# A change to a kernel

A Trainium2 kernel in Tile. Each change is traced through the code before it is run; then its result is given, and at the end why.

## The inputs

From the reference program:

~~~python
D_MODEL = 1024
BATCH = 1
SEQ = 1024
DEPTH = 1
CTX_LEN = 256
GRID_W = 64
MLA_HEADS = 8
NOPE_DIM = 64
ROPE_DIM = 32
V_DIM = 64
QK_DIM = NOPE_DIM + ROPE_DIM
Q_LORA = 256
KV_LORA = 128
MLA_WIDTH = MLA_HEADS * V_DIM
F_GROUPS = 4
F_GROUP_DIM = 128
F_WIDTH = F_GROUPS * F_GROUP_DIM
D_MIX = MLA_WIDTH + F_WIDTH
IN_SPLITS = (Q_LORA, KV_LORA, ROPE_DIM, MLA_WIDTH, F_WIDTH, F_WIDTH)
D_IN = sum(IN_SPLITS)
ROPE_BASE = 10000.0
Q_BLOCK = 128
LN_EPS = 1e-6
DEEPNORM_ALPHA = (2.0 * DEPTH) ** 0.25
DEEPNORM_BETA = (8.0 * DEPTH) ** -0.25
kernel_name = "hybrid_mla_fnet_prefix_block"
_drawn_inputs = setup_inputs
def setup_inputs(seed: int = 0) -> dict:
    key = jax.random.key(seed)
    ks = jax.random.split(key, 20)
    f32 = jnp.float32
    nrm = lambda k, shape, s: jax.random.normal(k, shape, f32) * s
    return {
        "x": nrm(ks[0], (BATCH, SEQ, D_MODEL), 1.0),
        "c": nrm(ks[1], (BATCH, D_MODEL), 1.0),
        "ctx": nrm(ks[2], (BATCH, CTX_LEN, D_MODEL), 1.0),
        "c_ctx": nrm(ks[3], (D_MODEL,), 1.0),
        "w_ada": nrm(ks[4], (DEPTH, D_MODEL, 3 * D_MODEL), 0.5 * D_MODEL ** -0.5),
        "b_ada": nrm(ks[5], (DEPTH, 3 * D_MODEL), 0.02),
        "w_in": nrm(ks[6], (DEPTH, D_MODEL, D_IN), D_MODEL ** -0.5),
        "b_in": nrm(ks[7], (DEPTH, D_IN), 0.02),
        "q_norm_g": 1.0 + nrm(ks[8], (DEPTH, Q_LORA), 0.02),
        "w_q_up": nrm(ks[9], (DEPTH, Q_LORA, MLA_HEADS * QK_DIM), Q_LORA ** -0.5),
        "kv_norm_g": 1.0 + nrm(ks[10], (DEPTH, KV_LORA), 0.02),
        "w_kv_up": nrm(ks[11], (DEPTH, KV_LORA, MLA_HEADS * (NOPE_DIM + V_DIM)), KV_LORA ** -0.5),
        "w_fourier": nrm(ks[12], (DEPTH, F_WIDTH, F_WIDTH), F_WIDTH ** -0.5),
        "b_fourier": nrm(ks[13], (DEPTH, F_WIDTH), 0.02),
        "w_out": nrm(ks[14], (DEPTH, D_MIX, D_MODEL), DEEPNORM_BETA * D_MIX ** -0.5),
        "b_out": nrm(ks[15], (DEPTH, D_MODEL), 0.02),
        "post_ln_g": 1.0 + nrm(ks[16], (DEPTH, D_MODEL), 0.02),
        "post_ln_b": nrm(ks[17], (DEPTH, D_MODEL), 0.02),
    }
def setup_inputs(seed=0):
    import zlib
    import numpy as np
    out = dict(_drawn_inputs(seed))
    spreads = {}
    factors = {'ctx': 8.0,
     'c_ctx': 8.0,
     'b_ada': 8.0,
     'b_in': 8.0,
     'q_norm_g': 8.0,
     'w_q_up': 8.0,
     'kv_norm_g': 8.0,
     'w_kv_up': 3.114,
     'b_fourier': 64.0,
     'b_out': 22.193,
     'post_ln_g': 7.963,
     'post_ln_b': 8.226}
    for name, (base, spread) in spreads.items():
        noise = np.random.default_rng([zlib.crc32(name.encode()), seed]).standard_normal(out[name].shape)
        drawn = base * np.exp(spread * noise) if base else spread * noise
        out[name] = __import__('jax').numpy.asarray(drawn.astype(out[name].dtype))
    for name, factor in factors.items():
        out[name] = (out[name] * factor).astype(out[name].dtype)
    return out
~~~

## The kernel

This version passes the check below. Parts that the changes do not touch are left out, as marked.

~~~python
import math
from contextlib import ExitStack
import numpy as np
import concourse.bass as bass
import concourse.tile as tile
from concourse import mybir
from concourse.masks import make_identity
from concourse._compat import with_exitstack
F32 = mybir.dt.float32
F32R = mybir.dt.float32r
F16 = mybir.dt.float16
I32 = mybir.dt.int32
# ... lines 13 to 16 left out
PSUM = bass.MemoryType.PSUM
P = 128
D = 1024
T = 1024
TC = 256
HEADS = 8
QK = 96
EPS = 1e-6
ALPHA = 2.0 ** 0.25
SCALE = 1.0 / math.sqrt(QK)
NU4 = int('30')
# ... lines 28 to 44 stand in the diff
LO_LAST = LO_CUTS
INSIDE = (((4, 18, 20), (5, 22, 23), (6, 26, 26), (7, 28, 29)), ((0, 30, 31), (1, 31, 32)))
NHI = int('8')
EB = int('3')
FT = eval("{'k': [0, 0, 1], 'q': [1, 2], 'r': 4, 'p': [5, 5], 'v': [11, 14, 15, 16, 17], 'g': 18}")
ETB = int('3')
LAG = int('2')
EHB = int('3')
BP = False
BQ = {"0": False, "1": True, "v": "v"}['0']
BV = False
BACC = {'dynamic_dma_scratch_size': int('1024')}
LIFT = 15.0 * math.log(2.0)
@with_exitstack
def tile_hybrid_block(ctx: ExitStack, tc: tile.TileContext, a, out, dbg=None):
    nc = tc.nc
    const = ctx.enter_context(tc.tile_pool(name="const", bufs=1))
    big = ctx.enter_context(tc.tile_pool(name="big", bufs=NU4))
    small = ctx.enter_context(tc.tile_pool(name="small", bufs=2))
    def u4(shape, dt, name):
        return big.tile(shape, dt, tag="u4", name=name)
    def u5(shape, dt, name):
        return pools["e"].tile(shape, dt, tag="E", name=name, bufs=EB)
    pools = {}
    def tr(name):
        return pools["tr"].tile([P, 512], F32, tag="tr", name=name)
    def split(hi, lo, src, eng=None):
        nc.gpsimd.tensor_scalar(out=hi, in0=src, scalar1=1.0, scalar2=0.0, op0=ALU.mult, op1=ALU.add)
        (eng or nc.vector).tensor_tensor(out=lo, in0=src, in1=hi.bitcast(F32), op=ALU.subtract)
    rest = []
    def hi_v(hi, lo, src):
        nc.vector.tensor_scalar(out=hi, in0=src, scalar1=1.0, scalar2=0.0, op0=ALU.mult, op1=ALU.add)
        rest.append((hi, lo, src))
    def lo_v():
        hi, lo, src = rest.pop()
        nc.vector.tensor_tensor(out=lo, in0=src, in1=hi.bitcast(F32), op=ALU.subtract)
    def value(hi):
        return hi.bitcast(F32) if hi.dtype == F32R else hi
    def split_ps(hi, lo, ps, scale=None):
        if scale is None:
# ... lines 85 to 90 left out
    def rsqrt(y, v, n):
        hv = small.tile([P, n], F32, tag="rs_v", name="rs_v")
        t = small.tile([P, n], F32, tag="rs_t", name="rs_t")
        nc.scalar.activation(out=t, in_=v, func=AF.Sqrt, bias=eps)
        nc.vector.tensor_scalar(out=hv, in0=v, scalar1=EPS, scalar2=-0.5, op0=ALU.add, op1=ALU.mult)
# ... lines 96 to 101 left out
        nc.vector.scalar_tensor_tensor(out=y, in0=t, scalar=1.5, in1=y, op0=ALU.add, op1=ALU.mult)
    def ln_stats(mv, xt):
        st = small.tile([P, 2, 6], F32, tag="bn", name="bn")
# ... lines 105 to 107 left out
    def dump(name, ap):
        if dbg is not None and name in dbg:
            nc.sync.dma_start(out=dbg[name], in_=ap)
    def mm3(ps, pairs, start=True):
        n = len(pairs)
        for i, (sh, sl, mh, ml) in enumerate(pairs):
            nc.tensor.matmul(ps, lhsT=sh, rhs=mh, start=(start and i == 0), stop=False)
            nc.tensor.matmul(ps, lhsT=sh, rhs=ml, start=False, stop=False)
            nc.tensor.matmul(ps, lhsT=sl, rhs=mh, start=False, stop=(i == n - 1))
    cols = const.tile([P, 51], F32, name="cols")
    nc.sync.dma_start(out=cols, in_=a["cols"])
    cc, bada, bfm, qg, kg, bfo = (cols[:, c0:c1] for c0, c1 in ((0, 16), (16, 32), (32, 44), (44, 46), (46, 47), (47, 51)))
    lift = const.tile([P, 1], F32, name="lift")
    nc.vector.memset(lift, LIFT)
# ... lines 122 to 126 left out
    nc.vector.tensor_tensor(out=sel4[:, 0:2], in0=ident[:, 0:2], in1=ident[:, 32:34], op=ALU.add)
    nc.vector.tensor_tensor(out=sel4[:, 2:4], in0=ident[:, 64:66], in1=ident[:, 96:98], op=ALU.add)
    tr_ctx, ps_ctx, start_ctx = ExitStack(), ExitStack(), ExitStack()
    pools["tr"] = tr_ctx.enter_context(tc.tile_pool(name="ps_tr", bufs=3, space=PSUM, reuse_waits="tile"))
    pools["mm"] = ps_ctx.enter_context(tc.tile_pool(name="ps_mm", bufs=5, space=PSUM, reuse_waits="tile"))
# ... lines 132 to 135 left out
    def i4(shape, name):
        return init.tile(shape, F32, tag="i4", name=name)
# ... lines 138 to 144 left out
    class WBlock:
# ... lines 146 to 154 left out
        def split(self, kh, act=False, k0=0, k1=4):
            if k0 == 0:
                self.parts = (u4([P, 4, 256], F32R, f"wh{self.col}_{kh}"),
                              u4([P, 4, 256], F32R, f"wl{self.col}_{kh}"))
            hi, lo = self.parts
            (split_ps if act else split)(hi[:, k0:k1], lo[:, k0:k1], self.raw[kh][:, k0:k1])
            for k in range(k0, k1):
                self.hi[4 * kh + k] = hi[:, k, :]
                self.lo[4 * kh + k] = lo[:, k, :]
    class WPack:
# ... lines 165 to 167 left out
        def load(self, kh, i):
            raw = self.raw[kh, i] = u4([P, 4, 256], F32, f"wr{kh}{i}")
            for k in range(4):
                b0, b1 = max(0, 4 * i - 3 * k), min(3, 4 * i + 4 - 3 * k)
                if b0 < b1:
                    p0 = 3 * k + b0 - 4 * i
                    nc.sync.dma_start(out=raw[:, p0:p0 + b1 - b0, :].rearrange("p b c -> p (b c)"),
                                      in_=w_in[:, 4 * kh + k, self.col + 256 * b0:self.col + 256 * b1])
        def split(self, kh, i, how=None, p0=0, p1=4):
            if p0 == 0:
                self.parts = (u4([P, 4, 256], F32R, f"wh{kh}{i}"), u4([P, 4, 256], F32R, f"wl{kh}{i}"))
            hi, lo = self.parts
            (how or split)(hi[:, p0:p1], lo[:, p0:p1], self.raw[kh, i][:, p0:p1])
            for p in range(p0, p1):
                k, b = divmod(4 * i + p, 3)
                self.blocks[b].hi[4 * kh + k] = hi[:, p, :]
                self.blocks[b].lo[4 * kh + k] = lo[:, p, :]
    mod = const.tile([P, 8, 4], F32, name="mod")
    w_mod = a["w_ada"].rearrange("(k p) (s c) -> p k s c", p=P, s=3)
    GROUPS = [(i,) for i in range(8)]
    ada, ada_ps, ada_rows = {}, {}, {}
    def load_group(g):
        n = P * len(GROUPS[g])
        kk = 512 // n
        c0 = P * GROUPS[g][0]
        for k0 in range(0, 8, kk):
            w = i4([P, kk, 2, n], f"wada{g}_{k0}")
            for j in range(2):
                nc.sync.dma_start(out=w[:, :, j], in_=w_mod[:, k0:k0 + kk, j, c0:c0 + n])
            for i in range(kk):
                ada[g, k0 + i] = w[:, i]
    def ada_mms(g):
        n = P * len(GROUPS[g])
        ps = ada_ps[g] = tr(f"ada{g}")
# ... lines 202 to 206 left out
        row = small.tile([P, 256], F32, tag="h", name="row", bufs=4)
        nc.scalar.activation(out=row[:, 0:n], in_=ps[:, 0:n], func=AF.Copy)
        ada_rows[g] = row
    def ada_out(g):
# ... lines 211 to 216 left out
        nc.vector.tensor_tensor(out=mod[:, dts, 0:2], in0=pv[:, :, 0:2],
                                in1=bada[:, d0:d0 + m].unsqueeze(2).to_broadcast([P, m, 2]), op=ALU.add)
        nc.vector.scalar_tensor_tensor(out=mod[:, dts, 2:4], in0=pv[:, :, 2:4], scalar=1.0,
                                       in1=bada[:, 8 + d0:8 + d0 + m].unsqueeze(2).to_broadcast([P, m, 2]),
                                       op0=ALU.add, op1=ALU.add)
    def norm_factors(tiles, which, mv=None):
        n = len(tiles)
        if mv is None:
            mv = small.tile([P, n, 2], F32, tag="mv", name=f"mv_{which}")
            for i, t in enumerate(tiles):
                ln_stats(mv[:, i, :], t)
        nm = small.tile([P, n], F32, tag="nm", name=f"nm_{which}")
        nc.vector.tensor_scalar_mul(nm, mv[:, :, 0], -1.0)
        rs = small.tile([P, n], F32, tag="rs", name=f"rs_{which}")
# ... lines 231 to 234 left out
    def layer_norm_apply(tiles, factors, engines=("v",), cs=slice(0, D)):
        nm, rs = factors
        for i, t in enumerate(tiles):
            eng = {"v": nc.vector, "g": nc.gpsimd}[engines[i % len(engines)]]
            eng.tensor_scalar(out=t[:, cs], in0=t[:, cs], scalar1=nm[:, i:i + 1], scalar2=rs[:, i:i + 1],
                              op0=ALU.add, op1=ALU.mult)
    def modulate(tiles, dt, which, hi, lo):
        n = len(tiles) * P
        pt = tr(f"h{which}_{dt}")
        for i, t in enumerate(tiles):
            nc.tensor.transpose(pt[:, i * P:(i + 1) * P], t[:, dt * P:(dt + 1) * P], ident)
        h = small.tile([P, 512], F32, tag="h", name="h", bufs=4)
        nc.scalar.activation(out=h[:, :n], in_=pt[:, :n], func=AF.Identity,
                             scale=mod[:, dt, 2 + which:3 + which], bias=mod[:, dt, which:which + 1])
        split(hi, lo, h[:, :n])
# ... lines 250 to 254 left out
    def fm_mms(ps, w, m, half, ks, parts=range(3)):
        cs = slice(m * P, (m + 1) * P)
        for k in ks:
            h = hT[k, half]
            for p in parts:
                nc.tensor.matmul(ps, lhsT=(w.hi, w.lo, w.hi)[p][k][:, cs], rhs=h[:, p // 2],
                                 start=(k == 0 and p == 0), stop=(k == 7 and p == 2))
    fps, xps, xnT = {}, {}, {}
    def x_tr(half, dt, ts=range(4)):
        if ts[0] == 0:
            xps[half, dt] = tr(f"x{half}_{dt}")
# ... lines 266 to 268 left out
    def x_out(half, dt):
        if (half, dt // 2) not in xnT:
            shape, name = [P, 2, 512], f"xnT{half}{dt // 2}"
            xnT[half, dt // 2] = i4(shape, name) if half else u4(shape, F32, name)
# ... lines 273 to 276 left out
    def h_tile(half, dt):
# ... lines 278 to 282 left out
        h = small.tile([P, 512], F32, tag="h", name="h", bufs=4)
        nc.scalar.activation(out=hh[:, 0], in_=xt, func=AF.Identity, scale=sc, bias=sh)
        nc.gpsimd.tensor_scalar(out=h, in0=xt, scalar1=sc, scalar2=sh, op0=ALU.mult, op1=ALU.add)
        nc.vector.tensor_tensor(out=hh[:, 1], in0=h, in1=hh[:, 0].bitcast(F32), op=ALU.subtract)
    def h_first(half, dt):
        hh = hT[dt, half] = u4([P, 2, 512], F32R, f"h{half}{dt}")
        xt, sc, sh = xps[half, dt], mod[:, dt, 2:3], mod[:, dt, 0:1]
        h = small.tile([P, 512], F32, tag="h", name="h", bufs=4)
        nc.scalar.activation(out=hh[:, 0], in_=xt, func=AF.Identity, scale=sc, bias=sh)
        nc.vector.tensor_scalar(out=h, in0=xt, scalar1=sc, scalar2=sh, op0=ALU.mult, op1=ALU.add)
        nc.vector.tensor_tensor(out=hh[:, 1], in0=h, in1=hh[:, 0].bitcast(F32), op=ALU.subtract)
    def fin(half, dt, gs, parts=range(3)):
        for g in gs:
            if dt == 0 and 0 in parts:
                name = f"fin{g}_{half}"
                fps[g, half] = mm(name) if g < 5 else tr(name)
            fm_mms(fps[g, half], wf[g // 2], g % 2, half, (dt,), parts)
    uh, upm, gf, gm = [], [], [], []
    def fin_out(half, g):
        ps, hs, bias = fps[g, half], slice(512 * half, 512 * half + 512), bfm[:, 4 + g:5 + g]
        if g < 4 and half == 0:
            if g % 2 == 0:
                uh.append(u4([P, 2, 512], F32, f"uh{g}"))
            nc.scalar.activation(out=uh[g // 2][:, g % 2], in_=ps, func=AF.Identity, bias=bias)
        elif g < 4:
            u, u0 = u4([P, 2, 512], F32, f"upm{g}"), uh[g // 2][:, g % 2]
            nc.vector.scalar_tensor_tensor(out=u[:, 0], in0=ps, scalar=bias, in1=u0, op0=ALU.add, op1=ALU.add)
            nc.vector.scalar_tensor_tensor(out=u[:, 1], in0=u0, scalar=bias, in1=ps, op0=ALU.subtract, op1=ALU.subtract)
            upm.append(u)
        else:
            if half == 0:
                gf.append(u4([P, T], F32, f"gt8{g - 4}"))
            nc.scalar.activation(out=gf[g - 4][:, hs], in_=ps, func=AF.Silu, bias=bias)
# ... lines 316 to 323 left out
    def gate_mms(cs):
        ps = tr(f"gate{cs[0]}")
        for c in cs:
            for j in range(4):
                k = 2 * c + j % 2
                nc.tensor.matmul(ps[32 * j:32 * j + 32, :], lhsT=sc32[:, k, :],
                                 rhs=w_gate[k][:, 512 * (j // 2):512 * (j // 2) + 512], start=(c == cs[0]),
                                 stop=(c == cs[-1]), tile_position=(0, 32 * j))
        nc.vector.tensor_tensor(out=gpart, in0=ps, in1=gpart, op=ALU.add)
    def gate_sums():
        t = small.tile([P, 512], F32, tag="h", name="gsum", bufs=4)
        for r in (0, 64):
            nc.sync.dma_start(out=t[r:r + 1, :], in_=gpart[r + 32:r + 33, :])
        for r in (0, 64):
            nc.vector.tensor_tensor(out=gpart[r:r + 1, :], in0=gpart[r:r + 1, :], in1=t[r:r + 1, :], op=ALU.add)
            nc.sync.dma_start(out=gsum[r // 64:r // 64 + 1, :], in_=gpart[r:r + 1, :])
    def gate_part(b, half):
        base, col, j = GATES[b]
        hs = slice(512 * half, 512 * half + 512)
        for m in range(2):
# ... lines 344 to 348 left out
            dst = gm[i] if base == 0 else gf[i]
            nc.scalar.activation(out=dst[:, hs], in_=ps, func=AF.Silu, bias=bfm[:, base + i:base + i + 1])
# ... lines 351 to 354 left out
    with tc.manual_schedule(engines={ET.PE, ET.SP, ET.DVE, ET.Pool}):
# ... lines 356 to 367 left out
        factors = norm_factors(x_t[0:4], "x0")
# ... lines 369 to 375 left out
        wpack.split(0, 0, hi_v, 0, 3)
# ... lines 377 to 381 left out
        for p in range(3):
# ... lines 383 to 385 left out
            if p == 1:
                ada_out(1)
                h_tile(0, 1)
                wpack.split(0, 0, split_ps, 3, 4)
                wpack.split(0, 1, split_ps)
        xT(0, 2)
        mv1 = small.tile([P, 4, 2], F32, tag="mv", name="mv_x1")
        for dt in range(1, 8):
            if dt < 7:
                ada_mms(dt + 1)
                fin(0, dt, (0, 1, 2))
                if dt == 6:
                    factors = norm_factors(x_t[4:8], "x1", mv1)
# ... lines 399 to 402 left out
                if dt + 1 < 6:
                    wpack.split((dt + 1) // 3, (dt + 1) % 3, split_ps if dt < 2 else split)
# ... lines 405 to 418 left out
        for dt in range(7):
# ... lines 420 to 431 left out
            if dt == 5:
                gw[1].split(0)
# ... lines 434 to 480 left out
    def rope(dst, src, cos, sin, n, eng):
        t2 = small.tile([P, n, 32], F32, tag=f"rope{n}", name="rope", bufs=2 if n == 2 else 3)
        eng.tensor_tensor(out=dst, in0=src, in1=cos, op=ALU.mult)
        for hf in range(2):
            o, s = slice(16 * hf, 16 * hf + 16), slice(16 - 16 * hf, 32 - 16 * hf)
            eng.tensor_tensor(out=t2[:, :, o], in0=src[:, :, s], in1=sin[:, :, o], op=ALU.mult)
        nc.gpsimd.tensor_tensor(out=dst, in0=dst, in1=t2, op=ALU.add)
# ... lines 488 to 491 left out
    def token_tile(t):
        ps = mm(f"tm{t}")
        if t < 8:
            sl = slice(t % 4 * P, (t % 4 + 1) * P)
            mm3(ps[:, 0:416], [(hT[k, t // 4][:, 0, sl], hT[k, t // 4][:, 1, sl], wt_hi[k], wt_lo[k]) for k in range(8)])
            nc.vector.tensor_tensor(out=pt_(t), in0=ps[:, 0:416], in1=btm, op=ALU.add)
        else:
            sl = slice((t - 8) * P, (t - 7) * P)
            mm3(ps[:, 0:256], [(hc_hi[k // 4][:, k % 4, sl], hc_lo[k // 4][:, k % 4, sl],
                                wt_hi[k][:, 160:416], wt_lo[k][:, 160:416]) for k in range(8)])
            nc.vector.tensor_tensor(out=pt_(t)[:, 160:416], in0=ps[:, 0:256], in1=btm[:, 160:416], op=ALU.add)
        sq = small.tile([P, 512], F32, tag="h", name="sq", bufs=4)
        if t < 8:
            nc.scalar.activation(out=sq[:, 0:256], in_=pt_(t)[:, 0:256], func=AF.Square, accum_out=ssq[:, t:t + 1])
        nc.scalar.activation(out=sq[:, 0:128], in_=pt_(t)[:, 256:384], func=AF.Square, accum_out=ssk[:, t:t + 1])
    def normalise(t0, t1):
        ts = slice(t0, t1)
        if t0 < 8:
            nc.vector.tensor_scalar_mul(ssq[:, ts], ssq[:, ts], 1.0 / 256)
            rsqrt(rq[:, ts], ssq[:, ts], t1 - t0)
        nc.vector.tensor_scalar_mul(ssk[:, ts], ssk[:, ts], 1.0 / 128)
        rsqrt(rk[:, ts], ssk[:, ts], t1 - t0)
        for t in range(t0, t1):
# ... lines 515 to 517 left out
        for t in range(t0, t1, 2):
            src, dst = psb[t // 2][:, :, 384:416], kr[:, t:t + 2, 64:96]
            if t < 8:
                rope(dst, src, rcos[:, t:t + 2, :], rsin[:, t:t + 2, :], 2, nc.gpsimd)
            else:
                nc.gpsimd.tensor_scalar(out=dst, in0=src, scalar1=1.0, scalar2=0.0, op0=ALU.mult, op1=ALU.add)
    def latents_t(hf):
        cs = slice(512 * hf, 512 * hf + 512)
        for kt in range(2):
            pt = tr(f"qt{kt}{hf}")
            for i in range(4):
                nc.tensor.transpose(pt[:, i * P:(i + 1) * P], pt_(4 * hf + i)[:, kt * P:(kt + 1) * P], ident)
            split_ps(qT_hi[kt][:, cs], qT_lo[kt][:, cs], pt, scale=qg[:, kt:kt + 1])
        pt = tr(f"ckt{hf}")
        for i in range(4):
            nc.tensor.transpose(pt[:, i * P:(i + 1) * P], pt_(4 * hf + i)[:, 256:384], ident)
        split_ps(ck_hi[:, cs], ck_lo[:, cs], pt, scale=kg)
# ... lines 535 to 542 left out
    for kt in range(2):
        raw = u4([P, 768], F32, f"wqr{kt}")
        nc.sync.dma_start(out=raw, in_=a["w_q_up"][kt * P:(kt + 1) * P, :])
        hi = u4([P, 768], F32R, f"wqh{kt}")
        lo = u4([P, 768], F32R, f"wql{kt}")
        split(hi, lo, raw)
# ... lines 549 to 573 left out
    def map_weights():
        wp = u4([P, 2, 512], F32, "wp")
        wm = u4([P, 2, 512], F32, "wm")
        nc.gpsimd.tensor_tensor(out=wp, in0=wfa, in1=wfr, op=ALU.add)
# ... lines 578 to 580 left out
        split(wp_hi, wp_lo, wp)
        split(wm_hi, wm_lo, wm)
# ... lines 583 to 587 left out
    def q_mms(t, hg):
        sl = slice(t * P, (t + 1) * P)
        ps = mm(f"qup{t}{hg}")
        cs = slice(384 * hg, 384 * hg + 384)
        mm3(ps[:, 0:384], [(qT_hi[k][:, sl], qT_lo[k][:, sl], wq[k][0][:, cs], wq[k][1][:, cs])
                           for k in range(2)])
        qps[t, hg] = ps
    def q_out(t, hg):
        ps = qps[t, hg]
        pv = ps[:, 0:384].rearrange("p (h d) -> p h d", d=QK)
# ... lines 598 to 600 left out
    with tc.manual_schedule(engines={ET.PE}):
# ... lines 602 to 606 left out
        pt = tr("cktc")
# ... lines 608 to 612 left out
        pools["e"] = mid_ctx.enter_context(tc.tile_pool(name="epool", bufs=2, reuse_waits="tile"))
        qpool = mid_ctx.enter_context(tc.tile_pool(name="qpool", bufs=2, reuse_waits="tile"))
        q_sb = [qpool.tile([P, 4, 8, QK], F32, tag="q", name=f"q_sb{i}") for i in range(2)]
        def tables(nm, NK):
            tabs = []
            for ty in range(2):
# ... lines 619 to 621 left out
                for hf in range(2):
                    split(hi[:, 2 * hf:2 * hf + 2], lo[:, 2 * hf:2 * hf + 2], raw[:, 2 * hf:2 * hf + 2], nc.gpsimd if (nm, ty) in TABP else None)
# ... lines 624 to 642 left out
    split(wk[:, 0, :], wk[:, 1, :], wkr[:, 0, :])
    def ck(i, hl):
        if i < 8:
            return (ck_hi, ck_lo)[hl][:, i * P:(i + 1) * P]
        return ckc[:, hl, (i - 8) * P:(i - 7) * P]
# ... lines 648 to 652 left out
    def evac(hi, lo, ps, pool, scale=None):
        if not pool:
            sc = 1.0 if scale is None else scale
            on_act(lambda: nc.scalar.activation(out=hi, in_=ps, func=AF.Copy, scale=sc))
            if scale is None:
# ... lines 658 to 662 left out
        rows, n = ps.shape[0], 1
        for d in ps.shape[1:]:
            n *= d
        t = small.tile([P, 512], F32, tag="h", name="sp", bufs=4)
        tv = t[0:rows, 0:n]
        if len(ps.shape) > 2:
            tv = tv.rearrange("p (a b) -> p a b", b=ps.shape[-1])
        nc.scalar.activation(out=tv, in_=ps, func=AF.Copy, scale=1.0 if scale is None else scale)
        nc.gpsimd.tensor_scalar(out=hi, in0=tv, scalar1=1.0, scalar2=0.0, op0=ALU.mult, op1=ALU.add)
        (nc.vector if pool == "v" else nc.gpsimd).tensor_tensor(out=lo, in0=tv, in1=value(hi), op=ALU.subtract)
    def build_kt(pair, c, pool):
        ms = slice(pair * P, (pair + 1) * P)
        n = 512 if c < 2 else 256
        pt = tr(f"kt{pair}{c}")
        src = ((ck_hi[:, 512 * c:512 * c + 512], ck_lo[:, 512 * c:512 * c + 512]) if c < 2
               else (ckc[:, 0, :], ckc[:, 1, :]))
        mm3(pt[:, 0:n], [(wk[:, 0, ms], wk[:, 1, ms], *src)])
        for e in range(2):
            s = (2 * pair + e) % NSET
            if c < 2:
                hi, lo = KTh[s][0:64, 512 * c:512 * c + 512], KTl[s][0:64, 512 * c:512 * c + 512]
            else:
                hi, lo = KTc[s][0:64, 0, :], KTc[s][0:64, 1, :]
            evac(hi, lo, pt[64 * e:64 * e + 64, 0:n], pool)
    V = {}
    def build_v(grp, i2, pool):
        if grp == 0 and i2 % 2 == 0:
            V[grp, i2 // 2] = u4([P, 2, 2, 4, 2, 64], F16, f"V{grp}{i2}")
        elif i2 == 0:
# ... lines 692 to 694 left out
        pt = tr(f"v{grp}{i2}")
        for i in range(2):
            mm3(pt[:, 256 * i:256 * i + 256],
# ... lines 698 to 702 left out
    def build_qt(h, half, pool):
        pt = tr(f"qh{h}{half}")
        for i in range(4):
            nc.tensor.transpose(pt[0:QK, i * P:(i + 1) * P], q_sb[h // 4][:, h % 4, 4 * half + i, :], ident)
        QT = u4([P, 2, 512], F32R, f"QT{h}{half}")
        evac(QT[0:QK, 0, :], QT[0:QK, 1, :], pt[0:QK, :], pool, -SCALE)
        QTs[h, half] = QT
    NSET = 3
    KTh, KTl, KTc = [], [], []
    def key_rope():
        for s in range(NSET):
            KTh.append(u4([P, T], F32R, f"KTh{s}"))
            KTl.append(u4([P, T], F32R, f"KTl{s}"))
            if s == 0:
                c0 = u4([P, 2, 2, TC], F32R, "KTc0")
        KTc.extend([c0[:, 0], c0[:, 1], ckc_k1[:, 1]])
        for hf in range(3):
            n = 4 if hf < 2 else 2
            pt = tr(f"krt{hf}")
            for i in range(n):
                nc.tensor.transpose(pt[0:96, i * P:(i + 1) * P], kr[:, 4 * hf + i, :], ident)
            if hf < 2:
                cs = slice(512 * hf, 512 * hf + 512)
                split_ps(KTh[0][64:96, cs], KTl[0][64:96, cs], pt[64:96, :])
            else:
                split_ps(KTc[0][64:96, 0, :], KTc[0][64:96, 1, :], pt[64:96, 0:256])
    def key_rope_copy(s):
        for dst, src in ((KTh[s], KTh[0]), (KTl[s], KTl[0]), (KTc[s], KTc[0])):
            nc.sync.dma_start(out=dst[64:96].bitcast(F32), in_=src[64:96].bitcast(F32))
# ... lines 732 to 754 left out
    for rows, to in ((slice(0, 64), 0), (slice(64, 72), 1)):
        nc.gpsimd.tensor_scalar(out=wn[rows, to], in0=wnr[rows], scalar1=1.0, scalar2=0.0, op0=ALU.mult, op1=ALU.add)
# ... lines 757 to 763 left out
    for par, NK in enumerate((258, 256)):
# ... lines 765 to 768 left out
        if par == 1:
            tabs.append(tables("to", NK))
# ... lines 771 to 777 left out
        for ty, dst in ((0, AT), (1, BT)):
            tab = tabs[par][ty]
            for gp in range(2):
                ps = mm(f"pd{par}{ty}{gp}")
                cs = slice(P * gp, P * gp + P)
                mm3(ps[:, 0:NK], [(pq[nt][:, ty, 0, cs], pq[nt][:, ty, 1, cs], *tab[nt]) for nt in range(4)])
                split_ps(dst[:, gp, 0, :], dst[:, gp, 1, :], ps[:, 0:NK])
            if ty == 0:
                ps = mm(f"pn{par}")
                for nt in range(4):
                    rows = pq[nt].rearrange("p t h c -> p (t h c)")[:, 512:1024:64]
                    for hl in range(2):
                        nc.tensor.matmul(ps[0:8, 0:NK], lhsT=rows, rhs=tab[nt][hl], start=(nt == 0 and hl == 0),
                                         stop=(nt == 3 and hl == 1))
# ... lines 792 to 795 left out
        if par == 0:
            wsq = small.tile([P, 512], F32R, tag="h", name="wsq", bufs=4)
            nc.scalar.activation(out=wsq, in_=wkr[:, 1, :], func=AF.Square, scale=kg)
            ones = small.tile([P, P], F32R, tag="h", name="ones", bufs=4)
# ... lines 800 to 809 left out
        if par == 1:
            vrow = mm("vrow")
            dg = small.tile([P, 512], F32R, tag="h", name="dg", bufs=4)
# ... lines 813 to 816 left out
            split(wv[:, 0, :], wv[:, 1, :], wkr[:, 1, :])
    def fourier_out(par, m, alloc):
# ... lines 819 to 823 left out
        mm3(pa[:, 0:NK], [(wp_hi[:, gp, ms], wp_lo[:, gp, ms], AT[:, gp, 0, :], AT[:, gp, 1, :])
                          for gp in range(2)], False)
        mm3(pb[:, 0:NK], [(wm_hi[:, gp, ms], wm_lo[:, gp, ms], BT[:, gp, 0, :], BT[:, gp, 1, :])
                          for gp in range(2)])
        ta = small.tile([P, 512], F32, tag="h", name="ta", bufs=4)
        nc.scalar.activation(out=ta[:, 0:NK], in_=pa[:, 0:NK], func=AF.Identity, bias=bfo[:, m:m + 1])
        mf = mixf[m]
        if par == 0:
            outs = ((slice(0, 513, 2), 0, 257, ALU.subtract), (slice(1022, 512, -2), 1, 256, ALU.add))
        else:
            outs = ((slice(1, 512, 2), 0, 256, ALU.subtract), (slice(1023, 512, -2), 0, 256, ALU.add))
        for ks, r0, r1, op in outs:
            tf = small.tile([P, 512], F32, tag="h", name="tf", bufs=4)
            nc.vector.tensor_tensor(out=tf[:, r0:r1], in0=ta[:, r0:r1], in1=pb[:, r0:r1], op=op)
            nc.gpsimd.tensor_tensor(out=mf[:, ks], in0=tf[:, r0:r1], in1=mf[:, ks], op=ALU.mult)
        return ta
    if KR == 0:
        first_keys()
    for par, NK in enumerate((258, 256)):
        for m in range(4 if par == 0 else 2):
            ta = fourier_out(par, m, mm)
    ps_ctx.close()
    tr_ctx.close()
# ... lines 847 to 853 stand in the diff
            self.grp, self.e = self.h // 4, self.h % 2
            self.E, self.EH, self.ET = [None, None], [None, None], None
            self.mx = None
            self.po = None
            self.pt = {}
        def q(self, j):
            QT = QTs[self.h, self.pr // 2]
            qs = slice(((2 * self.pr + j) % 4) * P, ((2 * self.pr + j) % 4) * P + P)
            return QT[0:QK, 0, qs], QT[0:QK, 1, qs]
        def s_lat(self, j, c):
# ... lines 864 to 885 stand in the diff
                                 accum_out=sums[self.h][:, qt:qt + 1])
        def hi(self, j):
            self.EH[j] = pools["e"].tile([P, 2, 1280], F16, tag="EH", name="EH", bufs=EHB)
            for c0, c1, eng in (HI_LAST if self.n >= NLAST else HI_CUTS)[j]:
                o, i = self.EH[j][:, 0, c0:c1], self.E[j][:, c0:c1]
                if eng == "a":
                    nc.scalar.activation(out=o, in_=i, func=AF.Copy)
                else:
                    {"v": nc.vector, "p": nc.gpsimd}[eng].tensor_scalar(out=o, in0=i, scalar1=1.0, scalar2=0.0,
                                                                        op0=ALU.mult, op1=ALU.add)
        def lo(self, j):
            for c0, c1, eng in (LO_LAST if self.n >= NLAST else LO_CUTS)[j]:
                cs = slice(c0, c1)
                {"v": nc.vector, "p": nc.gpsimd}[eng].tensor_tensor(
                    out=self.EH[j][:, 1, cs], in0=self.E[j][:, cs], in1=self.EH[j][:, 0, cs], op=ALU.subtract)
            self.weights_t()
            nc.sync.dma_start(out=self.ET[:, j], in_=self.EH[j].rearrange("p l k -> p (l k)"), transpose=True)
        def weights_t(self):
            if self.ET is None:
                self.ET = pools["e"].tile([P, 2, 20, P], F16, tag="ET", name="ET", bufs=ETB)
        def on_pe(self, j):
            return (self.n, j) in ON_PE
        def e_tr(self, j, c):
            self.weights_t()
            kts = KCUT[c]
            pt = self.pt[j, c] = tr("et")
            for i, kt in enumerate(kts):
                nc.tensor.transpose(pt[:, i * P:(i + 1) * P], self.E[j][:, kt * P:(kt + 1) * P], ident)
# ... lines 914 to 916 left out
            hi, lo = self.ET[:, j, k0:k0 + n], self.ET[:, j, 10 + k0:10 + k0 + n]
            if "a" in what:
                nc.scalar.activation(out=hi, in_=pt, func=AF.Copy)
            if "v" in what:
                nc.vector.tensor_tensor(out=lo, in0=pt, in1=hi, op=ALU.subtract)
        def pv(self, kts, first=False, last=False):
            if first:
                self.po = tr("pv")
            po = self.po[:, 0:256]
            tiles = self.ET.rearrange("p j t q -> p (j t) q")
# ... lines 927 to 933 stand in the diff
                    else:
                        g = kt % 2
                        nc.tensor.matmul(po[64 * g:64 * g + 64], lhsT=v[:, 0], rhs=e, start=False,
                                         stop=(kt >= 8), tile_position=(0, 64 * g))
        def pv_top(self):
            mine, other = self.rows()
            self.pvt = small.tile([P, 512], F32, tag="h", name="pvt", bufs=4)
            nc.scalar.activation(out=self.pvt[mine, 0:256], in_=self.po[other, 0:256], func=AF.Copy)
            if RP:
                nc.scalar.activation(out=self.pvt[mine, 256:512], in_=self.po[mine, 0:256], func=AF.Copy)
# ... lines 944 to 946 left out
        def pv_out(self):
            mine, other = self.rows()
            (nc.gpsimd if RP else nc.vector).tensor_tensor(
                out=ats[self.h // 2][mine, 256 * self.pr:256 * self.pr + 256],
                in0=self.pvt[mine, 256:512] if RP else self.po[mine, 0:256], in1=self.pvt[mine, 0:256], op=ALU.add)
    ats, sums, rinv, rbs = {}, {}, {}, {}
    def sum_rows(h):
        rinv[h] = small.tile([P, 8], F32, tag="ri", name="ri", bufs=3)
        nc.vector.reciprocal(out=rinv[h], in_=sums[h])
    def finish_rows(pair, half):
        rb = small.tile([P, 4, 2, 64], F32, tag="h", name="rb", bufs=4)
        for e in range(2):
# ... lines 959 to 961 left out
            else:
                nc.gpsimd.tensor_scalar(out=o, in0=i, scalar1=1.0, scalar2=0.0, op0=ALU.mult, op1=ALU.add)
        rbs[pair, half] = rb
    def finish_pair(pair, half):
        hs = slice(512 * half, 512 * half + 512)
        rb = rbs[pair, half]
        pt = tr(f"r{pair}{half}")
# ... lines 969 to 975 left out
    ORDER = [4, 5, 6, 7, 0, 1, 2, 3]
# ... lines 977 to 983 left out
    def load_wo(kt, alloc=None):
        raws[kt] = alloc(f"wor{kt}") if alloc else u4([P, D], F32, f"wor{kt}")
        nc.sync.dma_start(out=raws[kt], in_=a["w_out"][kt * P:(kt + 1) * P, :])
    def prep(kt, n=2, part=None, how=None):
        part = part or (lambda name: u4([P, D], F32R, name))
        how = how or split
        src = mixf[kt - 4] if kt >= 4 else gm[kt]
        cs = [slice(D // n * i, D // n * (i + 1)) for i in range(n)]
        def gated(c):
            nc.vector.tensor_tensor(out=raws[kt][:, c], in0=raws[kt][:, c], in1=gate[0][:, c], op=ALU.mult)
        def parts(to, name, c, x):
            if kt not in to:
                to[kt] = (part(f"{name}h{kt}"), part(f"{name}l{kt}"))
            how(to[kt][0][:, c], to[kt][1][:, c], x[:, c])
        return ([lambda c=c: gated(c) for c in cs]
                + [lambda c=c: parts(wo, "wo", c, raws[kt]) for c in cs]
                + [lambda c=c: parts(mix, "m", c, src) for c in cs])
    HALVES = ((0, 512), (512, 1024))
    def out_mms(ps, t, i, cuts=HALVES):
        sl = slice(t * P, (t + 1) * P)
        kt = ORDER[i]
        mh, ml = mix[kt][0][:, sl], mix[kt][1][:, sl]
        wh, wl = wo[kt]
        for st, w in ((mh, wh), (mh, wl), (ml, wh)):
            for c in cuts:
                nc.tensor.matmul(ps[c], lhsT=st, rhs=w[:, c[0]:c[1]], start=(i == 0 and st is mh and w is wh),
# ... lines 1010 to 1020 stand in the diff
    for h in range(HEADS - 1):
        if h % 2:
            for c in range(3):
                fills[4 * h + FT['k'][c]].append(lambda c=c, p=(h + 1) // 2: build_kt(p, c, BP))
        for hf in range(2):
            fills[4 * h + FT['q'][hf]].append(lambda hf=hf, h1=h + 1: build_qt(h1, hf, BQ))
        if h % 2:
            p = h // 2
            fills[4 * h + FT['r']].append(lambda p=p: (finish_rows(p, 0), finish_rows(p, 1)))
            for hf in range(2):
# ... lines 1031 to 1035 left out
    def start_head(h):
        if h % 2 == 0:
            ats[h // 2] = u4([P, T], F32, f"at{h}")
        sums[h] = small.tile([P, 8], F32, tag="sums", name="sums")
    steps, pss = [], {}
    early = [(t, i) for i in range(len(INSIDE[0])) for t in range(2)]
    done = set()
# ... lines 1043 to 1045 left out
    warm = small.tile([P, 1], F32, tag="warm", name="warm")
    nc.scalar.activation(out=warm, in_=ta[:, 0:1], func=AF.Exp, scale=0.0)
    p0 = pairs[0]
    with tc.manual_schedule(engines={ET.PE}):
        VA, VB = eval('(1,3)')
        for i2 in range(VA):
            build_v(0, i2, False)
        p0.s_lat(0, 0)
        p0.s_lat(0, 1)
        p0.s_lat(0, 2)
        for i2 in range(VA, VB):
# ... lines 1057 to 1062 stand in the diff
            p0.exp(0)
        if "h0'" not in SEQ and not p0.on_pe(0):
            p0.hi(0)
        if "l0'" not in SEQ and not p0.on_pe(0):
            p0.lo(0)
        p0.s_lat(1, 0)
        p0.s_lat(1, 1)
        p0.s_lat(1, 2)
        for i2 in range(VB, 3):
# ... lines 1072 to 1077 stand in the diff
            p0.exp(1)
        if "h1'" not in SEQ:
            p0.hi(1)
        if "l1'" not in SEQ:
            p0.lo(1)
        for m in range(2, 4):
            fourier_out(1, m, tr)
    for m in range(4):
        dump(f"mixf{m}", mixf[m])
    with tc.manual_schedule(engines={{'P': ET.PE, 'V': ET.DVE, 'A': ET.Activation, 'G': ET.Pool, 'S': ET.SP}[c] for c in MAN}):
        for n in range(NP + LAG):
            nxt, prv = pairs.get(n + 1), pairs.get(n - LAG)
            h = n // 4
            if nxt is not None and (n + 1) % 4 == 0:
                start_head((n + 1) // 4)
            fill = fills[n]
            for kt, r, _ in INSIDE[0] + INSIDE[1]:
                if n == r:
                    load_wo(kt)
            for kt, _, r in INSIDE[0] + INSIDE[1]:
                if n == r:
                    steps += prep(kt, how=split_ps if n >= NP - 2 else None)
            for op in (SEQ2 if n >= NSEQ2 else SEQ):
                k = int(op[1]) if len(op) > 1 and op[1].isdigit() else 0
                who, c = nxt, op[0]
                if op[-1] == "'":
# ... lines 1104 to 1110 stand in the diff
                if c == "S":
                    for hf in range(3):
                        if len(op) == 2 or op[2] == "abc"[hf]:
# ... lines 1114 to 1119 stand in the diff
                    who.exp(k)
                elif op == "ga" or op == "gv":
                    for ab in ("a" if op == "ga" else "av"):
                        for f in late[ab]:
                            f()
                        late[ab].clear()
                elif c == "T":
                    who.e_tr(k, "abc".index(op[2]))
                elif c == "U":
                    who.e_out(k, "abc".index(op[2]))
                elif c == "h":
                    who.hi(k)
                elif c == "l":
                    who.lo(k)
                elif c == "P":
                    lst = PVL[int(op[1])]
                    who.pv(lst, first=lst[0] == 0, last=lst[-1] == 9)
                elif c == "R":
                    who.pv_out() if op == "Rv" else who.pv_top()
                elif c == "f":
# ... lines 1140 to 1143 left out
                elif c == "s":
                    if steps:
                        steps.pop(0)()
                elif c == "E":
                    if n >= NP - 1 and early:
                        t, i = early.pop(0)
                        done.add((t, i))
# ... lines 1151 to 1177 left out
    for kt in ORDER[sum(map(len, INSIDE)):]:
        load_wo(kt, tl)
        for step in prep(kt, 1, tw, split_ps):
# ... lines 1181 to 1188 left out
    def finish(t, ps):
# ... lines 1190 to 1192 left out
        nc.vector.scalar_tensor_tensor(out=xr, in0=xr, scalar=ALPHA, in1=bo, op0=ALU.mult, op1=ALU.add)
        st = small.tile([P, 3, 6], F32, tag="bnf", name="bnf")
        for j, c in enumerate(ps):
            cs = slice(*c)
            nc.vector.tensor_tensor(out=xr[:, cs], in0=ps[c], in1=xr[:, cs], op=ALU.add)
            nc.vector.bn_stats(out=st[:, j, :], in_=xr[:, cs])
        mv = small.tile([P, 2], F32, tag="mvf", name="mvf")
        nc.vector.bn_aggr(out=mv, in_=st[:, 0:len(ps), :])
        rs = small.tile([P, 1], F32, tag="rsf", name="rsf")
        if t == 7:
            nm = small.tile([P, 1], F32, tag="nmf", name="nmf")
            nc.vector.tensor_scalar(out=nm, in0=mv[:, 0:1], scalar1=-1.0, scalar2=0.0, op0=ALU.mult, op1=ALU.add)
        rsqrt(rs, mv[:, 1:2], 1)
        for c in ps:
            cs = slice(*c)
            if t == 7 and c[0] >= 512:
                nc.scalar.activation(out=xr[:, cs], in_=xr[:, cs], func=AF.Identity, bias=nm)
                nc.gpsimd.tensor_tensor(out=xr[:, cs], in0=xr[:, cs], in1=lng[:, cs], op=ALU.mult)
                continue
            nc.vector.scalar_tensor_tensor(out=xr[:, cs], in0=xr[:, cs], scalar=mv[:, 0:1], in1=lng[:, cs],
                                           op0=ALU.subtract, op1=ALU.mult)
        for c in ps:
            cs = slice(*c)
            nc.vector.scalar_tensor_tensor(out=xr[:, cs], in0=xr[:, cs], scalar=rs, in1=lnb[:, cs],
                                           op0=ALU.mult, op1=ALU.add)
            nc.sync.dma_start(out=out[sl, cs], in_=xr[:, cs])
    for t in range(3):
        if t not in pss:
            pss[t] = po_t(t)
    for i in range(8):
        for t in range(3):
            if (t, i) not in done:
                out_mms(pss[t], t, i)
    for t in range(3):
        finish(t, pss[t])
    for t in range(3, 7):
        ps = po_t(t)
        for i in range(8):
# ... lines 1231 to 1237 stand in the diff
    finish(7, ps)
    at_ctx.close()
def _constants():
    n = np.arange(512, dtype=np.float64)
    s = 1.0 / math.sqrt(1024 * 128)
    c = np.arange(128)[:, None]
    j = np.arange(64)[None, :]
    ct = np.cos(2 * np.pi * ((c * j) % 128) / 128) * s
    ct[:, 0] *= 0.5
    st = np.sin(2 * np.pi * ((c * j) % 128) / 128) * s
# ... lines 1248 to 1253 left out
    to = tab(2.0 * np.arange(256) + 1)
# ... lines 1255 to 1259 left out
    cs = np.cos(ang.astype(np.float64))
    sn = np.sin(ang.astype(np.float64))
    lay = lambda t: np.ascontiguousarray(t.reshape(8, 128, 32).transpose(1, 0, 2)).astype(np.float32)
    return {"dft": dft, "to": to, "te": te, "rcos": lay(np.concatenate([cs, cs], 1)),
# ... lines 1264 to 1286 left out
def kernel(**inputs):
# ... lines 1288 to 1292 left out
    for name, v in arrays.items():
        feed[f"in_{name}_dram"] = v
        aps[name] = nc.dram_tensor(f"in_{name}_dram", v.shape, mybir.dt.from_np(v.dtype), kind="ExternalInput").ap()
# ... lines 1296 to 1300 left out
~~~

## The check

Each version is built for the chip and then run in the instruction-level simulator with its race detector on. The run must end, and the outputs must be finite and agree with the reference within bounds. A version can fail by a data race, a semaphore race, a deadlock, NaN or inf, wrong values, a read of memory that it has not written, or a refusal by the build. The simulator fills memory that was never written with NaN and refuses most reads of bytes that still belong to an earlier tile. Tile gives a tile its slot at its first write; tiles of one tag take their slots in the order in which the code first writes them, while other ready work may be reordered; a deadlock over slots is found when the kernel is built.

## Change 1, to the kernel above

~~~diff
--- before.py
+++ after.py
@@ -28,17 +28,16 @@
 PVT = '1' == '1'
 RP = '0' == '1'
 MAN = 'PVAGS'
-ON_PE = {(n, 1) for n in range(0, 32, 2)}
+ON_PE = set()
 KCUT = ((0, 1, 2, 3), (4, 5, 6, 7), (8, 9))
-SEQ = "S0a S0b s x1' P0 l0' S0c ga m0 f P1 t0 h1' gv T1a' S1b Ra S1a Rv U1a' S1c T1b' T1c' x0 m1 t1 f U1b' U1c' s l1' ga gv h0".split()
+SEQ = "h0' s S0b f ga S0a P0 S1a P1 S1c S0c m0 l0' gv S1b c0 x1' h1' t0 Ra m1 Rv x0 c1 t1 s l1' f ga gv".split()
 PVL = eval('[[0,1,2,3,4],[5,6,7,8,9]]')
 TABP = eval('(("to", 0),)')
 HI_CUTS = (((0, 1280, 'a'),), ((0, 1280, 'a'),))
 LO_CUTS = (((0, 1280, 'p'),), ((0, 1280, 'p'),))
 RBE = 'p'
 GME = 'p'
-BIA = 'v'
-SEQ2 = "S0a S0b s s x1' E P0 l0' S0c ga m0 f P1 E E t0 h1' gv T1a' S1b Ra S1a Rv U1a' S1c T1b' T1c' x0 m1 t1 f U1b' U1c' s s l1' ga gv h0 s s".split()
+SEQ2 = "h0' s s S0b f ga S0a E P0 S1a P1 E E S1c S0c m0 l0' gv S1b c0 x1' h1' t0 Ra m1 Rv x0 c1 t1 s s l1' f ga gv s s".split()
 NSEQ2 = int('30')
 NLAST = int('28')
 HI_LAST = HI_CUTS
@@ -847,7 +846,8 @@
     at_ctx = ExitStack()
     pools["tr"] = at_ctx.enter_context(tc.tile_pool(name="ps_tr2", bufs=3, space=PSUM, reuse_waits="tile"))
     ps_s = at_ctx.enter_context(tc.tile_pool(name="ps_s", bufs=1, space=PSUM, reuse_waits="tile"))
-    SA = ps_s.tile([P, 2560], F32, tag="SS", name="SS")
+    SL = [ps_s.tile([P, 1024], F32, tag=f"SL{j}", name=f"SL{j}") for j in range(2)]
+    SC = ps_s.tile([P, 512], F32, tag="SC", name="SC")
     class Pair:
         def __init__(self, n):
             self.n, self.h, self.pr = n, n // 4, n % 4
@@ -864,22 +864,23 @@
             s = self.h % NSET
             if c < 2:
                 cs = slice(512 * c, 512 * c + 512)
-                k, o = (KTh[s][0:QK, cs], KTl[s][0:QK, cs]), 1536 * j + 512 * c
+                k, to = (KTh[s][0:QK, cs], KTl[s][0:QK, cs]), SL[j][:, cs]
             else:
-                k, o = (KTc[s][0:QK, 0, :], KTc[s][0:QK, 1, :]), 1024 + 256 * j
-            mm3(SA[:, o:o + k[0].shape[-1]], [(*self.q(j), *k)])
+                k, to = (KTc[s][0:QK, 0, :], KTc[s][0:QK, 1, :]), SC[:, 256 * j:256 * j + 256]
+            mm3(to, [(*self.q(j), *k)])
+        def minimum(self, j, src, dst, c):
+            nc.vector.tensor_scalar(out=dst, in0=src, scalar1=0.0, scalar2=3e38, op0=ALU.add, op1=ALU.min,
+                                    accum_out=self.mx[:, c:c + 1])
         def max_lat(self, j):
             if j == 0:
-                self.mx = small.tile([P, 4], F32, tag="mx", name="mx")
+                self.mx = small.tile([P, 6], F32, tag="mx", name="mx")
             self.E[j] = u5([P, 1280], F32, "E")
-            nc.vector.tensor_scalar(out=self.E[j], in0=SA[:, 1280 * j:1280 * j + 1280], scalar1=0.0, scalar2=3e38,
-                                    op0=ALU.add, op1=ALU.min, accum_out=self.mx[:, 2 + j:3 + j])
+            self.minimum(j, SL[j], self.E[j][:, 0:1024], 2 + j)
+        def max_ctx(self, j):
+            self.minimum(j, SC[:, 256 * j:256 * j + 256], self.E[j][:, 1024:1280], 4 + j)
         def bias(self, j):
-            if BIA == "a":
-                nc.scalar.activation(out=self.mx[:, j:j + 1], in_=self.mx[:, 2 + j:3 + j], func=AF.Identity, bias=lift)
-            else:
-                {"v": nc.vector, "p": nc.gpsimd}[BIA].tensor_scalar(out=self.mx[:, j:j + 1], in0=self.mx[:, 2 + j:3 + j], scalar1=LIFT, scalar2=0.0,
-                                    op0=ALU.add, op1=ALU.add)
+            nc.vector.tensor_scalar(out=self.mx[:, j:j + 1], in0=self.mx[:, 2 + j:3 + j], scalar1=self.mx[:, 4 + j:5 + j],
+                                    scalar2=LIFT, op0=ALU.min, op1=ALU.add)
         def exp(self, j):
             qt = 2 * self.pr + j
             nc.scalar.activation(out=self.E[j], in_=self.E[j], func=AF.Exp, scale=-1.0, bias=self.mx[:, j:j + 1],
@@ -927,7 +928,7 @@
             for hl in range(2):
                 for kt in kts:
                     v = V[self.grp, kt // 4][:, kt // 2 % 2, kt % 2, self.h % 4]
-                    t, d = 10 * hl + kt, 20 + (kt + 2) % 10 - kt
+                    t, d = 10 * hl + kt, 20
                     e = tiles[:, t:t + d + 1:d, :]
                     if hl == 0:
                         nc.tensor.matmul(po, lhsT=v.rearrange("p l c -> p (l c)"), rhs=e, start=(kt == 0), stop=False)
@@ -1010,11 +1011,10 @@
                                  stop=(i == 7 and st is ml))
     def po_t(t):
         if t % 4 < 2:
-            o = 1536 * (t % 4)
-            return {c: SA[:, o + c[0]:o + c[1]] for c in HALVES}
+            return {c: SL[t % 4][:, c[0]:c[1]] for c in HALVES}
         if t % 4 == 2:
             return {c: tr(f"o{t}{c[0]}") for c in HALVES}
-        return {HALVES[0]: SA[:, 1024:1536], HALVES[1]: tr(f"o{t}")}
+        return {HALVES[0]: SC, HALVES[1]: tr(f"o{t}")}
     NP = 4 * HEADS
     fills = {n: [] for n in range(NP + LAG)}
     fills[0] = [lambda: build_qt(0, 1, False)] + [lambda i2=i2: build_v(0, i2, False) for i2 in range(3, 5)]
@@ -1057,6 +1057,8 @@
             build_v(0, i2, False)
         if "m0'" not in SEQ:
             p0.max_lat(0)
+        if "c0'" not in SEQ:
+            p0.max_ctx(0)
         if "t0'" not in SEQ:
             p0.bias(0)
         if "x0'" not in SEQ:
@@ -1072,6 +1074,8 @@
             build_v(0, i2, False)
         if "m1'" not in SEQ:
             p0.max_lat(1)
+        if "c1'" not in SEQ:
+            p0.max_ctx(1)
         if "t1'" not in SEQ:
             p0.bias(1)
         if "x1'" not in SEQ:
@@ -1104,7 +1108,7 @@
                     who = pairs.get(n)
                 if c in "PR":
                     who = prv
-                if c in "SCmtxhlPRTU" and who is None:
+                if c in "SmctxhlPRTU" and who is None:
                     continue
                 if c in "hlTU" and who.on_pe(k) != (c in "TU"):
                     continue
@@ -1114,6 +1118,8 @@
                             who.s_lat(k, hf)
                 elif c == "m":
                     who.max_lat(k)
+                elif c == "c":
+                    who.max_ctx(k)
                 elif c == "t":
                     who.bias(k)
                 elif c == "x":
@@ -1231,7 +1237,7 @@
             out_mms(ps, t, i)
         finish(t, ps)
     ps = dict(zip(((0, 512), (512, 768), (768, 1024)),
-                  (tr("o70"), SA[:, 1024:1280], SA[:, 0:256])))
+                  (tr("o70"), SC[:, 0:256], SL[0][:, 0:256])))
     for c in ps:
         for i in range(8):
             out_mms(ps, 7, i, (c,))
~~~

### Trace

1. Diff in order.
- `ON_PE` becomes empty; `SEQ` and `SEQ2` are reordered; `BIA` is removed.
- PSUM tile `SA` (5 banks) becomes `SL0`, `SL1` (2 banks each) and `SC` (1 bank).
- `s_lat` writes `SL[j]` and `SC`. `max_lat` reads 1024 columns, and a new `max_ctx` reads 256. `mx` grows to 6 columns, and `bias` takes the min of two columns.
- `pv` uses a fixed stride `d = 20`.
- `po_t` and the tail of tile 7 use `SL`/`SC`.
- The prologue and dispatch gain `c`; the skip string becomes `"SmctxhlPRTU"`.

2. PSUM space. `SL0` and `SL1` are 4096 bytes each, `SC` is 2048, and `ps_tr2` has 3 banks: 2+2+1+3 = 8 banks. No matmul output crosses a bank, since the slices are 0:512, 512:1024 and 256 columns of `SC`.

3. Does a `start` in `SC` destroy the other half? In the loop the order is `S1c S0c`, each a complete `mm3` of three matmuls. The Trainium skill (PSUM page) says `first_mm` clears written bits over the bank, not data. The S1c group is complete when S0c starts, so its data in 256:512 stays and `c1` reads it later. In the prologue S0c finishes before S1c. No group is open across another. Nothing separates `c0` on VectorE from a PE write of the same bank except Tile's bank-level tracking, which covers both as one tile `SC`.

4. Are all scores written before they are read? In trip n for pair n+1: S0b, S0a, then S1a, S1c, S0c, m0, S1b, c0, t0, m1, x0, c1, t1. m0 needs S0a/S0b (done), c0 needs S0c, m1 needs S1a/S1b, c1 needs S1c. E columns 0:1024 and 1024:1280 are both written before `exp`: x0 follows c0, and x1' runs in trip n+1 after c1. `max_ctx` needs `self.E[j]` and `self.mx`, which `max_lat` creates earlier. All are written in time.

5. Is the bias right? Scores are negated by `-SCALE`. Columns 2+j and 4+j hold minima, and `op0=ALU.min` with pointer `mx[4+j]`, then add `LIFT`, equals the old min over 1280 plus `LIFT`. The operands are [P,1] fp32 in SBUF on VectorE; one pointer with one immediate is legal. Columns 0 and 1 are separate destinations. `mx` is 24 bytes and pads to 32, as 16 bytes did.

6. Key order in `pv`. Formerly j=1 read `SA[:, 1280:2560]`, context first, so tile kt sat at position (kt+2)%10. Now both j have latents first and context at 8 and 9. With d=20, kt=0 takes tiles 0 and 20; kt=9, hl=1 takes 19 and 39, inside the 40 of `ET`. The transposing DMA writes hi to 0..9 and lo to 10..19. The stride matches.

7. Prologue. `"h0'"`, `"l0'"`, `"x1'"`, `"h1'"`, `"l1'"` are in SEQ, so they are skipped; m0, c0, t0, x0, m1, c1, t1 run for p0. Trip 0 then does h0', l0', x1', h1', l1' for p0: each exactly once. In the middle (n=15), x0 of pair 16 precedes h0' of pair 16 in trip 16. At n=31 `nxt` is None, so S, m, c, t, x0 are skipped while pair 31 gets h0', l0', x1', h1', l1'. At 32 and 33 only P and R act on a pair.

8. Slots for E (3). The sequence is (n,0),(n,1),(n+1,0),(n+1,1). m0 in trip n needs (n-1,1), last read by l1' in trip n-1. m1 needs (n,0), last read by l0', which is written before m1 in the same trip. EH (3): h0' needs (n-2,1); h1' needs (n-1,0), read by the DMA of l0' in trip n-1. ET (3): l0' of n needs pair n-3, whose P1 was in trip n-1. `mx` (2): m0 needs pair n-1, last read by x1' in trip n-1. Every release is earlier in program order on all five engines.

9. `tr` slots (3). The first f comes before P0 rather than between P0 and P1. Its tiles are drained by ga and gv, and `pv` is drained by Rv. Old code held pv plus f's tiles before gv; new code holds the same number. The second f comes after Rv, with no `et` tiles left. No extra demand.

10. Did moving x1' behind the first f break a reader of `sums`? `finish_rows` sits at 4h+4, after x1' of pair 4h+3 in trip 4h+3. The call of `sum_rows` is not printed. At the trip's end it would be safe; within the first f it would read too early. This stays open.

11. Does `finish_pair` at trip 4h+5 read `ats` before Rv of pair 4h+3? The first f is before Rv and the second after it in both versions, so the relation is unchanged. K and Q builds end by trip 4h+2, before S in 4h+3.

12. `u4` slots (30). The first f now precedes P0; at n=17 P0 reads V group 0 for the last time with key tiles 0 to 4. Other live tiles are partly unprinted, so no total can be formed. The second s/f pair is also swapped, which can shift one allocation inside a trip. Unproven.

13. Counts: `s` 2 and 2 in SEQ, 6 and 6 in SEQ2; `E` 3 and 3; `f` 2 and 2. Early work writes `SL[0]` and `SL[1]` only at n≥31, after m0 and m1 of pair 31 in trip 30. Eight entries fit nine E.

14. Tail. t=3 uses `SC`, t=4 and 5 `SL`, t=7 `SC[:, 0:256]` and `SL[0][:, 0:256]`, after `finish(3)` and `finish(4)` in the written order. Bank groups for t=7 run one after another.

15. Transposing DMAs all go through `nc.sync`, one stream, so the crossbar hazard between streams does not arise. The operand stays F16.

16. Weighing. No printed line fails. The riskiest new access is `max_ctx` on the shared bank `SC`, closed by complete `mm3` groups and `c0`/`c1` placed after `S0c`/`S1c`. What remains is the `u4` slot pressure near trip 17 and the unprinted `sum_rows` call. The forecast is a pass, with deadlock as the main alternative.

Verdict before the run: it passes the check (chance of passing: 81 in 100).

### Result

The version passed the check. It also gave the right result on a Trainium2 chip.

## Why change 1 passed

A near version read memory that it had not written, or went out of bounds:

~~~text
RuntimeError: Attempt to read data for sbuf tensor E_2736 (id: 336) accessed memory that's potentially conflicting with
  - psb1_1444 (line 137, id: 186)
~~~

From that version to this one (the hunks that bear on the fault; 5 others are left out):

~~~diff
--- before.py
+++ after.py
@@ -29,7 +29,7 @@
 RP = '0' == '1'
 MAN = 'PVAGS'
-ON_PE = {(n, 1) for n in range(0, 32, 2)}
+ON_PE = set()
 KCUT = ((0, 1, 2, 3), (4, 5, 6, 7), (8, 9))
-SEQ = "S0a S0b s x1' P0 l0' S0c ga m0 f P1 t0 h1' gv T1a' S1b Ra S1a Rv U1a' S1c T1b' T1c' x0 m1 t1 f U1b' U1c' s l1' ga gv h0".split()
+SEQ = "h0' s S0b f ga S0a P0 S1a P1 S1c S0c m0 l0' gv S1b c0 x1' h1' t0 Ra m1 Rv x0 c1 t1 s l1' f ga gv".split()
 PVL = eval('[[0,1,2,3,4],[5,6,7,8,9]]')
 TABP = eval('(("to", 0),)')
@@ -38,6 +38,5 @@
 RBE = 'p'
 GME = 'p'
-BIA = 'v'
-SEQ2 = "S0a S0b s s x1' E P0 l0' S0c ga m0 f P1 E E t0 h1' gv T1a' S1b Ra S1a Rv U1a' S1c T1b' T1c' x0 m1 t1 f U1b' U1c' s s l1' ga gv h0 s s".split()
+SEQ2 = "h0' s s S0b f ga S0a E P0 S1a P1 E E S1c S0c m0 l0' gv S1b c0 x1' h1' t0 Ra m1 Rv x0 c1 t1 s s l1' f ga gv s s".split()
 NSEQ2 = int('30')
 NLAST = int('28')
@@ -865,20 +865,21 @@
             if c < 2:
                 cs = slice(512 * c, 512 * c + 512)
-                k, o = (KTh[s][0:QK, cs], KTl[s][0:QK, cs]), 1536 * j + 512 * c
+                k, to = (KTh[s][0:QK, cs], KTl[s][0:QK, cs]), SL[j][:, cs]
             else:
-                k, o = (KTc[s][0:QK, 0, :], KTc[s][0:QK, 1, :]), 1024 + 256 * j
-            mm3(SA[:, o:o + k[0].shape[-1]], [(*self.q(j), *k)])
+                k, to = (KTc[s][0:QK, 0, :], KTc[s][0:QK, 1, :]), SC[:, 256 * j:256 * j + 256]
+            mm3(to, [(*self.q(j), *k)])
+        def minimum(self, j, src, dst, c):
+            nc.vector.tensor_scalar(out=dst, in0=src, scalar1=0.0, scalar2=3e38, op0=ALU.add, op1=ALU.min,
+                                    accum_out=self.mx[:, c:c + 1])
         def max_lat(self, j):
             if j == 0:
-                self.mx = small.tile([P, 4], F32, tag="mx", name="mx")
+                self.mx = small.tile([P, 6], F32, tag="mx", name="mx")
             self.E[j] = u5([P, 1280], F32, "E")
-            nc.vector.tensor_scalar(out=self.E[j][:, 0:1024], in0=SA[:, 1536 * j:1536 * j + 1024], scalar1=0.0, scalar2=3e38,
-                                    op0=ALU.add, op1=ALU.min, accum_out=self.mx[:, 2 + j:3 + j])
+            self.minimum(j, SL[j], self.E[j][:, 0:1024], 2 + j)
+        def max_ctx(self, j):
+            self.minimum(j, SC[:, 256 * j:256 * j + 256], self.E[j][:, 1024:1280], 4 + j)
         def bias(self, j):
-            if BIA == "a":
-                nc.scalar.activation(out=self.mx[:, j:j + 1], in_=self.mx[:, 2 + j:3 + j], func=AF.Identity, bias=lift)
-            else:
-                {"v": nc.vector, "p": nc.gpsimd}[BIA].tensor_scalar(out=self.mx[:, j:j + 1], in0=self.mx[:, 2 + j:3 + j], scalar1=LIFT, scalar2=0.0,
-                                    op0=ALU.add, op1=ALU.add)
+            nc.vector.tensor_scalar(out=self.mx[:, j:j + 1], in0=self.mx[:, 2 + j:3 + j], scalar1=self.mx[:, 4 + j:5 + j],
+                                    scalar2=LIFT, op0=ALU.min, op1=ALU.add)
         def exp(self, j):
             qt = 2 * self.pr + j
@@ -1058,4 +1058,6 @@
         if "m0'" not in SEQ:
             p0.max_lat(0)
+        if "c0'" not in SEQ:
+            p0.max_ctx(0)
         if "t0'" not in SEQ:
             p0.bias(0)
@@ -1073,4 +1075,6 @@
         if "m1'" not in SEQ:
             p0.max_lat(1)
+        if "c1'" not in SEQ:
+            p0.max_ctx(1)
         if "t1'" not in SEQ:
             p0.bias(1)
@@ -1115,4 +1119,6 @@
                 elif c == "m":
                     who.max_lat(k)
+                elif c == "c":
+                    who.max_ctx(k)
                 elif c == "t":
                     who.bias(k)
~~~

The easiest place to break is the split of one evacuation into two. `exp` reads all 1280 columns of `self.E[j]`, but `max_lat` now writes only `self.E[j][:, 0:1024]`. The rest is filled by `self.minimum(j, SC[:, 256 * j:256 * j + 256], self.E[j][:, 1024:1280], 4 + j)` in `max_ctx`. It is called by `c0` and `c1` in both sequences, ahead of `x0` and the next trip's `x1'`, and by `p0.max_ctx(0)` and `p0.max_ctx(1)` ahead of the exponentials of pair 0. 1024 + 256 = 1280, so every byte is written.

The near version had the short write `out=self.E[j][:, 0:1024]` and no `max_ctx`. Columns 1024:1280 kept bytes of an older tile. The message names the read of an `E` tile and the older tile `psb1_1444`; the reader is likely `exp`, since no instruction is named. The rule, that the simulator refuses most reads of bytes still belonging to an earlier tile, comes from the check and the message.

The new `bias` also takes the smaller of columns 2+j and 4+j, so the context scores enter the shift.

The trace in hindsight. The forecast was right. Step 4 decided it: it names both column ranges of `E` and places `c0` before `x0` and `c1` before the next trip's `x1'`. Recounted: 8 banks; E predecessors (n-1,1) and (n,0); `ET` tiles 19 and 39 of 40; eight early entries against nine `E` slots in trips 31 to 33.

Steps 10 to 12 rested on left-out lines: the `sum_rows` call, the place of `finish_pair`, and the `u4` total. The pass settles the first and third as harmless in this version, with no cycle over `u4` slots found at the build. The last step ranked `SC` bank sharing as the riskiest access; the near run shows the uncovered `E` columns were the sharper risk, which step 4 had closed.

To carry over. When one full-width write of a tile is split into partial writes, add up the columns and check that every part is issued, in the prologue as well as in the loop, before the first full-width read.
